# A change to a kernel

A Trainium2 kernel in raw Bass. Each change is traced through the code before it is run; then its result is given, and at the end why.

## The inputs

From the reference program:

~~~python
D_MODEL = 1024
BATCH = 1
SEQ = 256
DEPTH = 2
MIX_WIDTH = D_MODEL
M_HEADS = 4
M_HEAD_DIM = (MIX_WIDTH // 2) // M_HEADS
M_WIDTH = M_HEADS * M_HEAD_DIM
A_HEADS = 8
A_HEAD_DIM = (MIX_WIDTH - M_WIDTH) // A_HEADS
A_WIDTH = A_HEADS * A_HEAD_DIM
D_FF = 4 * D_MODEL
CONV_WIDTH = 5
M_CHUNK = 64
DILATED_PATTERNS = ((128, 1), (512, 4), (2048, 16))
BAND_BLOCK = 64
ROPE_THETA = 10000.0
NORM_EPS = 1e-6
NEG_INF = -1e30
IN_SPLITS = (M_WIDTH, M_WIDTH, M_WIDTH, M_WIDTH, 2 * M_HEADS, 2 * M_HEADS, A_WIDTH, A_WIDTH, A_WIDTH)
IN_WIDTH = 4 * M_WIDTH + 4 * M_HEADS + 3 * A_WIDTH
N_MIXERS = 2
POOL_WINDOWS = (2, 4, 8, 16)
POOL_GROUPS = len(POOL_WINDOWS)
POOL_GROUP_DIM = D_MODEL // POOL_GROUPS
N_HEADS = 16
N_KV_GROUPS = 4
HEADS_PER_GROUP = N_HEADS // N_KV_GROUPS
HEAD_DIM = D_MODEL // N_HEADS
Q_DIM = N_HEADS * HEAD_DIM
KV_DIM = N_KV_GROUPS * HEAD_DIM
N_BRANCHES = 3
IN_PROJ_DIM = Q_DIM + 2 * N_BRANCHES * KV_DIM + N_BRANCHES * N_HEADS
CMP_STRIDE = 16
def setup_inputs(seed=0):
    out = dict(first_inputs(seed))
    for name, value in second_inputs(seed + 1).items():
        if name != "x":
            out[name + "_2"] = value
    return out
def setup_inputs(seed=0):
    import zlib
    import numpy as np
    out = dict(_drawn_inputs(seed))
    spreads = {}
    factors = {'gate_i_b': 8.0,
     'head_norm_g': 3.848,
     'nsa_pe_k_2': 8.0,
     'nsa_w1_k_2': 3.085,
     'nsa_w2_k_2': 3.171,
     'nsa_pe_v_2': 3.909}
    for name, (base, spread) in spreads.items():
        noise = np.random.default_rng([zlib.crc32(name.encode()), seed]).standard_normal(out[name].shape)
        drawn = base * np.exp(spread * noise) if base else spread * noise
        out[name] = __import__('jax').numpy.asarray(drawn.astype(out[name].dtype))
    for name, factor in factors.items():
        out[name] = (out[name] * factor).astype(out[name].dtype)
    return out
~~~

## The kernel

This version passes the check below. Parts that the changes do not touch are left out, as marked.

~~~python
import math
from contextlib import ExitStack
import numpy as np
import concourse.bass as bass
from concourse import mybir
F32 = mybir.dt.float32
F32R = mybir.dt.float32r
I32 = mybir.dt.int32
ALU = mybir.AluOpType
ACT = mybir.ActivationFunctionType
AX = mybir.AxisListType
P = 128
S = 256
D = 1024
KB = D // P
# ... lines 16 to 21 left out
FE = 3584
# ... lines 23 to 26 left out
    def add(name, a):
        nonlocal n
        a = np.asarray(a, np.float32).reshape(P, -1)
        at[name] = (n, a.shape[1])
        parts.append(a)
        n += a.shape[1]
# ... lines 33 to 67 left out
class Op:
    def __init__(self, eng, fn, waits, part):
        self.eng, self.fn, self.waits, self.part = eng, fn, waits, part
        self.used = self.own = False
        self.extra = 0
        self.unit = None
        self.sem = self.value = None
class Mark:
    def __init__(self, sem, value):
        self.sem, self.value = sem, value
class End:
    def __init__(self, part, eng):
        self.part, self.eng = part, eng
        self.sem = self.value = None
def flat(w):
    return [v for u in w for v in flat(u)] if isinstance(w, (list, tuple)) else [w]
class Queues:
    def __init__(self, nc, sems):
        self.nc, self.sems = nc, sems
        self.parts = ["first"]
        self.part = "first"
        self.q = {}
        self.last = {}
        self.dcount = {}
        self.ends = []
    def enter(self, part):
        self.part = part
        self.parts.append(part)
        self.last = {}
    def end(self, name, eng):
        m = End(name, eng)
        self.ends.append(m)
        return m
    def add(self, eng, fn, waits, chain, own=None):
        ws = []
        for w in waits:
            ws += flat(w)
        ws = [w for w in ws if w is not None]
        prev = self.last.get(eng)
        if chain and prev is not None:
            ws.append(prev)
        for w in ws:
            if isinstance(w, Op):
                w.used = True
        op = Op(eng, fn, ws, self.part)
        if own is not None:
            op.sem, op.value, op.own = own[0], own[1], True
        self.q.setdefault((self.part, eng), []).append(op)
        if chain:
            self.last[eng] = op
        return op
    def pe(self, fn, *w, own=None):
        return self.add("tensor", fn, w, False, own)
    def v(self, fn, *w):
# ... lines 122 to 127 stand in the diff
        return Mark(sem, n)
    def number(self):
        count = {}
        after = {}
        for part in self.parts:
            side = part[1] if isinstance(part, tuple) else None
# ... lines 134 to 157 stand in the diff
            count = ends
            for m in self.ends:
                if m.part == (part[0] if side is not None else part):
                    m.sem, m.value = self.sems[m.eng], count.get(m.eng, 0)
    def emit(self, e, eng, part, seen):
        for op in self.q.get((part, eng), []):
            if op.unit is not None and op.unit >= self.n_units:
                continue
            need = {}
            for w in op.waits:
                if seen.get(w.sem, 0) < w.value:
                    need[w.sem] = max(need.get(w.sem, 0), w.value)
            for sem, value in need.items():
                e.wait_ge(sem, value)
                seen[sem] = value
            ins = op.fn(e)
            if ins is not None and (op.used or op.own):
                ins.then_inc(op.sem, 1 + op.extra)
class Banks:
# ... lines 177 to 183 left out
    def give(self, b, *ops):
        self.free[b] = list(ops)
def build(nc, d, out, tables):
    at, cons_cols, pool_cols = tables
    with ExitStack() as ctx:
        def sem(name):
# ... lines 190 to 196 stand in the diff
        LO = sb("LO", NHL * UNIT, F32R)
        cons = sb("cons", cons_cols)
        par = sb("par", 240)
        bcs = sb("bcs", 2 * D)
        X = sb("X", 2 * D)[:].rearrange("p (t n) -> p t n", t=2)
        XTH = sb("XTH", KB * S, F32R)[:].rearrange("p (k s) -> p k s", k=KB)
        XTL = sb("XTL", KB * S, F32R)[:].rearrange("p (k s) -> p k s", k=KB)
# ... lines 204 to 206 left out
        EPS = sb("EPS", 2)
        TMP2 = sb("TMP2", 512)
        AR = sb("AR", 16416)
        flag = sb("flag", N_EXP, I32)
        s_ring = [sem(f"s_ring{i}") for i in range(NSLOT)]
        s_bc = [sem(f"s_bc{i}") for i in range(2)]
        s_x2, s_id = sem("s_x2"), sem("s_id")
        s_x, s_c, s_p, s_out = sem("s_x"), sem("s_c"), sem("s_p"), sem("s_out")
        s_hi, s_lo, s_use = sem("s_hi"), sem("s_lo"), sem("s_use")
# ... lines 216 to 222 left out
        def sm(n):
            a = small[0]
            if a + n > 512:
                a = 0
            small[0] = a + n
            return SML[:, a:a + n]
# ... lines 229 to 231 left out
        held = []
        late = []
        def split(u):
            def sizes():
                src, k, n = units[u]
                return k * n
            def hi(e):
                if u >= len(units):
                    return None
                n = sizes()
                r, h = (u % NSLOT) * UNIT, (u % NHL) * UNIT
                return e.activation(HI[:, h:h + n], ring[:, r:r + n], ACT.Copy)
            def lo(e):
                if u >= len(units):
                    return None
                n = sizes()
                r, h = (u % NSLOT) * UNIT, (u % NHL) * UNIT
                return e.tensor_tensor(LO[:, h:h + n], ring[:, r:r + n],
                                       HI[:, h:h + n].bitcast(F32), ALU.subtract)
            loaded = Mark(s_ring[u % NSLOT], 16 * (u // NSLOT + 1))
            used = Mark(s_use, u - NHL + 1)
            q.add("scalar", hi, (loaded, used), False, own=(s_hi, u + 1)).unit = u
            q.add("vector", lo, (Mark(s_hi, u + 1),), False, own=(s_lo, u + 1)).unit = u
# ... lines 255 to 262 stand in the diff
                units.append((src, k, n))
            if u == 0:
                for v in range(AHEAD):
                    split(v)
            held.append(u + AHEAD)
            if not defer:
                flush()
            h = (u % NHL) * UNIT
            view = lambda t: t[:, h:h + k * n].rearrange("p (k n) -> p k n", k=k)
            return view(HI), view(LO), Mark(s_lo, u + 1), (s_use, u + 1)
# ... lines 273 to 282 left out
        def of(ready, t):
            return ready[t] if isinstance(ready, dict) else ready
        def gemm_cols(w, a, b, nt, ready, swap=0, major=False, mid=None, banks=None):
            n = b - a
            kk = 4 if n > 256 else 8
# ... lines 288 to 290 left out
            def part(k0, t):
                hv, lv, mk, own = us[k0 // kk]
                _, bank, fr = banks[t]
                ts = slice((t ^ swap) * P, (t ^ swap) * P + P)
                return q.pe(group3(bank[:, 0:n], [
                    (XTH[:, k0 + k, ts], XTL[:, k0 + k, ts], hv[:, k, :], lv[:, k, :])
                    for k in range(kk)], k0 == 0, k0 + kk == KB),
# ... lines 298 to 304 stand in the diff
                    get(k0)
                for t in range(nt):
                    for k0 in range(0, KB, kk):
# ... lines 308 to 313 stand in the diff
                    for t in range(nt):
                        ops[t] = part(k0, t)
                    for f in (mid or {}).get(k0 // kk, ()):
                        f()
            return [(bk[0], bk[1][:, 0:n], ops[t]) for t, bk in enumerate(banks)]
        def gemm_rows(w, a, kb, hb, nt, acc, start, stop, ready, major=False):
            us, ops = [], {}
            def part(k0, t):
                hv, lv, mk, own = us[k0 // 2]
                ts = slice(t * P, t * P + P)
                for nh in range(2):
                    bk = acc[t * 2 + nh]
                    ns = slice(nh * 512, nh * 512 + 512)
                    first = start and k0 == 0
                    ops[t * 2 + nh] = q.pe(group3(psum[:, bk, :], [
                        (HTH[:, hb, k0 + k, ts], HTL[:, hb, k0 + k, ts], hv[:, k, ns],
                         lv[:, k, ns]) for k in range(2)], first, stop and k0 + 2 == kb),
                        ready, mk, acc_free[bk] if first else None,
                        own=own if (t, nh) == (nt - 1, 1) else None)
            def get(k0):
                us.append(unit(w[a + k0 * P:a + (k0 + 2) * P, :].rearrange("(k p) n -> p k n", p=P),
                               2, D, major and k0 + 2 == kb))
            if major:
# ... lines 337 to 346 left out
            return [ops[i] for i in sorted(ops)]
        bc_n = [0]
        bc_free = [None] * 2
        def bcast(src, n):
            i = bc_n[0] % 2
            bc_n[0] += 1
            dst = bcs[:, i * D:i * D + n]
# ... lines 354 to 379 left out
        BA = [4, 5, 6, 7]
# ... lines 381 to 388 left out
        def bc3(ap, n, axis=2):
            a = ap.unsqueeze(axis)
            sh = list(a.shape)
            sh[axis] = n
            return a.to_broadcast(sh)
        def to_cols(src, dst, nblk, ready):
            for tt in range(2):
                for k0 in range(0, nblk, 4):
# ... lines 397 to 402 left out
                    pv = bank.rearrange("p (k s) -> p k s", k=4)
# ... lines 404 to 407 left out
        def split_tile(src, tt, ready):
            op = None
            for k0 in range(0, KB, 4):
# ... lines 411 to 416 left out
                pv = bank.rearrange("p (k s) -> p k s", k=4)
# ... lines 418 to 424 left out
        def split_both(rows, ready):
            done = {}
            def tile(t):
                done[t] = split_tile(lambda k: rows[:, t, k * P:(k + 1) * P], t, ready[t])
            tile(0)
            late.append(lambda: tile(1))
            return done
        ROWS = AR[:, 0:2048].rearrange("p (t n) -> p t n", t=2)
        def norm(kind, g, b, source, cols=True, loaded=None):
# ... lines 434 to 436 left out
            stat, ops = {}, {}
            dst = ROWS if kind == "rms" and cols else X
            def gather(t):
                st = sm(12) if kind == "ln" else sm(2)
                for nh in range(2):
                    o = source(t, nh)
                    xs = X[:, t, nh * 512:nh * 512 + 512]
# ... lines 444 to 449 left out
            def apply(t):
                st, o = stat[t]
                x, r, mv = X[:, t, :], sm(1), sm(2)
                if kind == "ln":
                    o = q.v(lambda e: e.bn_aggr(mv, st), o)
                    o = q.a(lambda e: e.activation(r, mv[:, 1:2], ACT.Sqrt, bias=EPS[:, 0:1]), o)
                    q.v(lambda e: e.scalar_tensor_tensor(x, x, mv[:, 0:1], gv, ALU.subtract,
                                                         ALU.mult), mg)
                    q.v(lambda e: e.reciprocal(r, r), o)
                    ops[t] = q.v(lambda e: e.scalar_tensor_tensor(x, x, r, bv, ALU.mult, ALU.add),
                                 mb)
                else:
                    o = q.v(lambda e: e.tensor_tensor(mv[:, 0:1], st[:, 0:1], st[:, 1:2], ALU.add), o)
                    o = q.a(lambda e: e.activation(r, mv[:, 0:1], ACT.Sqrt, scale=1.0 / D,
                                                   bias=EPS[:, 1:2]), o)
                    q.v(lambda e: e.reciprocal(r, r), o)
                    ops[t] = q.v(lambda e: e.scalar_tensor_tensor(
                        dst[:, t, :], x, r, gv, ALU.mult, ALU.mult), mg)
            def turn(t):
                if cols:
                    done[t] = split_tile(lambda k: dst[:, t, k * P:(k + 1) * P], t, ops[t])
# ... lines 471 to 473 left out
            flush()
            gather(1)
            turn(0)
            apply(1)
            late.append(lambda: turn(1))
            bdone(gi, ops[1])
            if kind == "ln":
# ... lines 481 to 496 stand in the diff
            for nh in range(2):
                for tt, r in enumerate(gemm_cols(w, nh * 512, nh * 512 + 512, 2, yt_ready,
                                                 major=True, banks=[BA[nh], BA[2 + nh]])):
                    out[(tt, nh)] = r
            def source(tt, nh):
                k, bank, o = out[(tt, nh)]
                xs = X[:, tt, nh * 512:nh * 512 + 512]
                op = q.v(lambda e: e.scalar_tensor_tensor(
                    xs, xs, alpha, bank, ALU.mult, ALU.add), o)
# ... lines 506 to 509 left out
        def network(nt, chunks, wu, second, wd, acc, ready, swap=0, mid=None):
# ... lines 511 to 513 left out
            def up(c):
# ... lines 515 to 517 left out
                for tt, (k, bank, o) in enumerate(
                        gemm_cols(wu, a, a + n, nt, ready, swap, nt == 2 and c == 0)):
# ... lines 520 to 523 left out
                    parts.append(op)
                    if not second:
                        op = q.v(lambda e, g=g: e.tensor_tensor(g, g, g, ALU.mult), op)
                        hh[(c, tt)] = op
                if second:
                    for tt, (k, bank, o) in enumerate(
                            gemm_cols(wu, second + a, second + a + n, nt, ready, swap)):
                        g = GS[:, hb, tt, 0:n]
                        op = q.v(lambda e, g=g, bank=bank: e.tensor_tensor(g, g, bank, ALU.mult),
# ... lines 533 to 535 left out
            def turn(c):
                a, n = chunks[c]
                hb = c % 2
                nb = n // P
                for tt in range(nt):
# ... lines 541 to 547 left out
                    pv = bank[:, 0:n].rearrange("p (j s) -> p j s", j=nb)
# ... lines 549 to 581 left out
        def softmax_block(bank, nk, nh, mask, cnt, scale, W, fr_b, o):
            pv = bank.rearrange("p (h k) -> p h k", h=nh)
            w3 = W.rearrange("p (h k) -> p h k", h=nh)
            mx, l = sm(nh), sm(nh)
            rd = q.v(lambda e: e.scalar_tensor_tensor(w3, pv, scale, bc3(mask, nh, 1),
# ... lines 587 to 594 left out
        def transposed_block(blocks, PT, o, fr_pt):
            b, bank, fr = B4.take()
            nb = len(blocks)
# ... lines 598 to 605 left out
        def attention(nblk, qT, kz, v, mask, causal, W4, PT2, obanks, ready, heads, mid=None):
# ... lines 607 to 610 left out
            def weigh(n):
                qt, b = todo[n]
                nk = P if (causal and qt == 0) else S
                L = res[qt][0]
                k, bank, fr = B4.take()
                o = mms(k, bank[:, 0:2 * nk], [(qT[:, b, qt * P:(qt + 1) * P],
                                                kz(b)[:, :, 0:nk])], ready, fr)
                W = W4[:, n % 4, 0:2 * nk]
                w3 = W.rearrange("p (h k) -> p h k", h=2)
                nm = sm(2)
                rd = q.v(lambda e: e.scalar_tensor_tensor(
                    w3, bank[:, 0:2 * nk].rearrange("p (h k) -> p h k", h=2), 0.125,
                    bc3(mask[:, qt, 0:nk], 2, 1), ALU.mult, ALU.add), o, wfree[n % 4])
                B4.give(k, rd)
                o = q.v(lambda e: e.tensor_reduce(nm, w3, AX.X, ALU.max, negate=True))
                for h in range(2):
                    o2 = q.a(lambda e, h=h: e.activation(
                        w3[:, h, :], w3[:, h, :], ACT.Exp, bias=nm[:, h:h + 1],
                        accum_out=L[:, 2 * b + h:2 * b + h + 1]), o)
                probs[n] = W, nk // P, o2
# ... lines 631 to 636 left out
            def gather(n):
                qt, b = todo[n]
                kt = probs[n][1]
                for h in range(2):
# ... lines 641 to 644 left out
                    last = mms(ob, psum[:, ob, col:col + 64],
# ... lines 646 to 660 left out
        def hybrid(l, source):
# ... lines 662 to 664 left out
            A = lambda a, n: AR[:, a:a + n]
# ... lines 666 to 668 left out
            kz = A(2080, 2048).rearrange("p (b h s) -> p b h s", b=4, h=2)
            qk = A(2080, 2048).rearrange("p (b s) -> p b s", b=8)
            mv, mo = two(A(4128, 1024)), two(A(5152, 1024))
# ... lines 672 to 675 left out
            Y = two(A(10272, 2048))
# ... lines 677 to 679 left out
            HM = Y[:, :, 0:512]
            TM = A(15392, 1024)
# ... lines 682 to 691 left out
            def conv(part):
# ... lines 693 to 704 left out
                for j in range(part * 4, part * 4 + 4):
                    q.v(lambda e, j=j: e.tensor_scalar(
                        qk[:, j, :], pad[:, j, 0:S], cw[:, l, j, 0:1], None, ALU.mult), c, m_p)
                    for k in range(1, 5):
                        o2 = q.v(lambda e, j=j, k=k: e.scalar_tensor_tensor(
# ... lines 710 to 736 left out
            conv_done, qk_op = conv(1)
# ... lines 738 to 751 left out
            o = q.v(lambda e: e.tensor_tensor(CC, G[:, :, 0:8], BB, ALU.subtract))
            cc_op = o
            for tt, (k, bank, o) in enumerate(gemm_cols(w_in, 1536, 2048, 2, xr)):
                mo_op = q.a(lambda e, tt=tt, bank=bank: e.activation(
                    mo[:, tt, :], bank, ACT.Sigmoid), o)
# ... lines 757 to 766 left out
            for qt in range(2):
                for hp in range(2):
                    b, bank, fr = B4.take()
                    def sc(e, qt=qt, hp=hp, bank=bank):
                        for h in range(2):
                            hd = hp * 2 + h
                            ins = e.matmul(bank[:, h * S:(h + 1) * S],
# ... lines 774 to 780 stand in the diff
                    B4.give(b, qs_op)
            todo = [(dr, qt) for dr in range(2) for qt in range(2)]
            ranges = ((0, P), (0, S), (0, S), (P, S))
            wf, ptf = [None, None], [None, None]
            logw, multiplied, turned = {}, {}, {}
            def weigh(n):
                dr, qt = todo[n]
                k0, k1 = ranges[n]
                nk = k1 - k0
                cbb = BA[dr * 2:dr * 2 + 2]
                if qt == 0:
                    def cb(e):
                        for h in range(4):
                            ins = e.matmul(
                                psum[:, cbb[h // 2], (h % 2) * S:(h % 2) * S + S],
                                lhsT=ident[0:8, dr * 4 + h:dr * 4 + h + 1].to_broadcast([8, P]),
                                rhs=CT, start=True, stop=True)
                        return ins
                    cbo[dr] = q.pe(cb, ct_op, acc_free[cbb[0]], acc_free[cbb[1]])
                mask = C2("mask_b" if dr else "mask_f")
                W = W2[:, n % 2, 0:4 * nk]
                w3 = W.rearrange("p (h k) -> p h k", h=4)
                nm, en = sm(4), sm(4)
                for hp in range(2):
                    pv = psum[:, cbb[hp], :].rearrange("p (h k) -> p h k", h=2)
                    acc_free[cbb[hp]] = q.v(lambda e, hp=hp, pv=pv: e.tensor_tensor(
                        w3[:, hp * 2:hp * 2 + 2, :], pv[:, :, k0:k1],
                        bc3(mask[:, qt, k0:k1], 2, 1), ALU.add), cbo[dr], wf[n % 2])
                o = q.v(lambda e: e.tensor_reduce(nm, w3, AX.X, ALU.max, negate=True))
                o3 = q.v(lambda e: e.tensor_tensor(
                    en, nm, BB[:, qt, dr * 4:dr * 4 + 4], ALU.subtract))
                for h in range(4):
                    o2 = q.a(lambda e, h=h: e.activation(
                        w3[:, h, :], w3[:, h, :], ACT.Exp, bias=nm[:, h:h + 1]), o)
                o3 = q.a(lambda e: e.activation(en, en, ACT.Exp), o3)
                logw[n] = W, w3, en, o3
            def products(n):
                dr, qt = todo[n]
                k0, k1 = ranges[n]
                W, w3, en, o3 = logw[n]
                den, ad = sm(4), sm(4)
                qv = qks[:, qt, :].rearrange("p (h k) -> p h k", h=4)
                for h in range(4):
                    w_op = q.v(lambda e, h=h: e.scalar_tensor_tensor(
                        w3[:, h, :], w3[:, h, :], 1.0, qv[:, h, k0:k1], ALU.mult, ALU.mult,
                        accum_out=den[:, h:h + 1]), o3, qs_op)
                q.v(lambda e: e.scalar_tensor_tensor(ad, den, -1.0, den, ALU.mult, ALU.max))
                q.v(lambda e: e.tensor_tensor(en, en, ad, ALU.max))
                q.v(lambda e: e.reciprocal(en, en))
                multiplied[n] = w_op
# ... lines 831 to 843 left out
            def gather(n):
# ... lines 845 to 859 left out
                hm = HM[:, qt, :].rearrange("p (h k) -> p h k", h=4)
                if dr == 0:
                    r = q.v(lambda e: e.tensor_tensor(hm, ov, bc3(en, P), ALU.mult), o)
                else:
                    tm = TM[:, 0:512].rearrange("p (h k) -> p h k", h=4)
                    r = q.v(lambda e: e.tensor_tensor(tm, ov, bc3(en, P), ALU.mult), o)
                    q.v(lambda e: e.tensor_tensor(hm, hm, tm, ALU.add))
# ... lines 867 to 870 left out
            weigh(0)
            mids = {2064: {0: stage((products, 0))},
                    2576: {0: stage((turn, 0), (products, 1)), 1: stage((gather, 0))}}
            for dst, c0 in ((aq, 2064), (ak, 2576)):
                for tt, (k, bank, o) in enumerate(gemm_cols(w_in, c0, c0 + 512, 2, xr, mid=mids[c0])):
                    rd, aop = rope(bank.rearrange("p (h c) -> p h c", h=8),
                                   dst[:, tt, :].rearrange("p (h c) -> p h c", h=8), 8,
                                   C2("cos")[:, tt, :], C2("sin")[:, tt, :], TM[:, 0:512], o, m_c)
                    B4.give(k, rd)
                weigh(1 + (c0 > 2064))
            for tt, (k, bank, o) in enumerate(gemm_cols(
                    w_in, 3088, 3600, 2, xr,
# ... lines 883 to 895 stand in the diff
                def go(e, tt=tt, bank=bank):
                    for j in range(4):
                        ins = e.transpose(bank[:, j * P:(j + 1) * P], ak[:, tt, j * P:(j + 1) * P],
                                          ident)
                    return ins
                t = q.pe(go, aop, fr)
                pv = bank.rearrange("p (k s) -> p k s", k=4)
# ... lines 903 to 927 stand in the diff
                ob = (BA[0], BA[2])[qt]
                y_ops[qt] = acc_free[ob] = q.v(lambda e: e.tensor_tensor(
                    Y[:, qt, 512:1024].rearrange("p (h c) -> p h c", h=8),
# ... lines 931 to 937 stand in the diff
            if l == 1:
                load_pool(xop)
            last = network(2, [(c * 512, 512) for c in range(8)], d["w_up"][l], 0, d["w_down"][l],
                           BA, xr)
            return residual(1.0, last)
        pool_in = {}
        def load_pool(ready):
            for name, a, n, src in (("sc", 8704, D, d["pool_scale_2"][0].partition_broadcast(P)),
                                    ("pm", 10752, 2048, d["poolm"])):
                pool_in[name] = AR[:, a:a + n], q.dma("gpsimd", s_p, AR[:, a:a + n], src, ready)
            pw = AR[:, 6656:8704].rearrange("p (g n) -> p g n", g=8)
            pool_in["pw"] = pw, q.dma("gpsimd", s_c, pw, d["pool_w_2"][0].rearrange(
                "g (c p) n -> p (g c) n", p=P), ready)
        def pool_layer(source):
            ready = list(norm("rms", d["final_g"], None, source, False)[0].values())
            sc, ms = pool_in["sc"]
# ... lines 954 to 957 left out
            for kp in range(4):
                b, bank, fr = B4.take()
                def go(e, kp=kp, bank=bank):
                    for h in range(2):
                        k = kp * 2 + h
                        for jt in range(2):
                            ins = e.matmul(bank[:, h * S:(h + 1) * S],
                                           lhsT=X[:, jt, k * P:(k + 1) * P], rhs=pm[:, jt, k // 2, :],
                                           start=jt == 0, stop=jt == 1)
                    return ins
                o = q.pe(go, ready, mk, fr)
# ... lines 969 to 984 left out
            def mixed(tt, nh):
                b, bank, o = outs[(tt, nh)]
                t = AR[:, 4096:4608]
                xs = X[:, tt, nh * 512:nh * 512 + 512]
                r = q.v(lambda e: e.tensor_tensor(t, bank, sc[:, nh * 512:nh * 512 + 512],
                                                  ALU.mult), o, ms)
                B4.give(b, r)
                return q.v(lambda e: e.scalar_tensor_tensor(xs, xs, ALPHA, t, ALU.mult, ALU.add))
            xc, _ = norm("ln", d["ln_g_2"][0, 0], d["ln_b_2"][0, 0], mixed)
# ... lines 994 to 999 stand in the diff
            two = lambda r: r.rearrange("p (t n) -> p t n", t=2)
            Q = two(A(0, 2048))
            KZ = [A(0, 2048).rearrange("p (g h s) -> p g h s", g=4, h=2),
                  A(2048, 2048).rearrange("p (g h s) -> p g h s", g=4, h=2)]
            KR = [two(A(8192, 1024)), two(A(9216, 1024))]
# ... lines 1005 to 1007 left out
            Y = two(A(8192, 2048))
# ... lines 1009 to 1011 left out
            TM = A(14336, 1024)
# ... lines 1013 to 1016 left out
            VBD = A(15744, 256).rearrange("p (g c) -> p g c", g=4)
# ... lines 1018 to 1021 left out
            for nh in range(2):
                for tt, (k, bank, o) in enumerate(gemm_cols(
                        w_in, nh * 512, nh * 512 + 512, 2, xc, major=nh == 0)):
                    rd, q_op = rope(bank.rearrange("p (h c) -> p h c", h=8),
                                    Q[:, tt, nh * 512:nh * 512 + 512].rearrange("p (h c) -> p h c", h=8),
                                    8, C2("cos")[:, tt, :], C2("sin")[:, tt, :], TM[:, 0:512], o)
# ... lines 1028 to 1036 left out
            qt_op = to_cols(lambda tt, k: Q[:, tt, k * P:(k + 1) * P],
                            lambda k0, nb, tt: qT[:, k0:k0 + nb, tt * P:(tt + 1) * P], 8,
                            [q_op, c_op])
            for kind, a in enumerate((1536, 2048)):
                for tt, (k, bank, o) in enumerate(gemm_cols(w_in, a, a + 512, 2, xc)):
                    kd = dup(KR[kind][:, tt, :])
                    rd, o2 = rope(bank[:, 0:256].rearrange("p (h c) -> p h c", h=4),
# ... lines 1044 to 1053 left out
            def both(hv, lv, src, *w):
                h = q.a(lambda e: e.activation(hv, src, ACT.Copy), *w)
                return q.v(lambda e: e.tensor_tensor(lv, src, hv.bitcast(F32), ALU.subtract), h)
            for kind in range(2):
                pe3 = bc3(PR(("pek", "pev")[kind]), 2)
                both(CBH[:, kind, :, 60:62], CBL[:, kind, :, 60:62], pe3, m_p, gt_op)
                for gp in range(2):
# ... lines 1061 to 1070 left out
                    pv = bank.rearrange("p (g n r c) -> p g n r c", g=2, n=16, r=8)
                    todo = []
                    for c in range(2):
                        ps = slice(64 * c, 64 * c + 64)
                        for a in range(2):
                            cv = [z[ps, kind, 8 * a:8 * a + 8, gp * 30:gp * 30 + 30].rearrange(
                                "p r (g n) -> p r g n", g=2) for z in (CBH, CBL)]
                            src = pv[ps, :, a:a + 15, :, c].rearrange("p g n r -> p r g n")
                            todo.append((cv, src))
                    for cv, src in todo:
                        h = q.a(lambda e, cv=cv, src=src: e.activation(cv[0], src, ACT.Copy), t)
                    for cv, src in todo:
                        cb_op = q.v(lambda e, cv=cv, src=src: e.tensor_tensor(
                            cv[1], src, cv[0].bitcast(F32), ALU.subtract), h)
# ... lines 1085 to 1091 stand in the diff
                        for g in range(4):
                            ins = e.transpose(bank[:, g * P:(g + 1) * P],
                                              KR[kind][:, tt, g * P:(g + 1) * P], ident)
                        return ins
                    t = q.pe(go, k_op, fr)
                    pv = bank.rearrange("p (k s) -> p k s", k=4)
# ... lines 1098 to 1104 stand in the diff
            z_op = q.v(lambda e: e.memset(VBD, 0.0))
            for kind, (w1n, w2n, pen) in enumerate((("nsa_w1_k_2", "nsa_w2_k_2", "pek"),
                                                    ("nsa_w1_v_2", "nsa_w2_v_2", "pev"))):
                w1h, w1l, mk, own1 = unit(d[w1n][0].rearrange("(r p) n -> p r n", p=P), 16, P)
                w2h, w2l, mk2, own2 = unit(d[w2n][0].unsqueeze(1), 1, 64)
# ... lines 1110 to 1119 left out
                pc = sm(1)
# ... lines 1121 to 1154 left out
            for qt in range(2):
                b, bank, fr = B4.take()
                def sc(e, qt=qt, bank=bank):
# ... lines 1158 to 1179 left out
                for xp in range(2):
# ... lines 1181 to 1188 left out
                    for x in range(2):
                        yv = Y[:, qt, :].rearrange("p (g x c) -> p g x c", g=4, x=4)[:, :, xp * 2 + x, :]
                        glv = gl.rearrange("p (g x) -> p g x", g=4)[:, :, xp * 2 + x]
                        y_op = q.v(lambda e, yv=yv, glv=glv, bank=bank, x=x: e.tensor_tensor(
                            yv, bank[:, x * 256:x * 256 + 256].rearrange("p (g c) -> p g c", g=4),
                            bc3(glv, 64), ALU.mult), o)
                    B4.give(b, y_op)
            y_ops = {}
            for kind in range(2):
                def heads(qt, L, last, kind=kind):
                    q.v(lambda e: e.reciprocal(L, L), last)
                    q.v(lambda e: e.tensor_tensor(
                        L, L, GT[:, qt, :].rearrange("p (h b) -> p h b", b=3)[:, :, 1 + kind],
                        ALU.mult))
                    for hb in range(2):
                        ob = BA[qt * 2 + hb]
                        tm = TM[:, 0:512].rearrange("p (h c) -> p h c", h=8)
                        acc_free[ob] = q.v(lambda e, ob=ob, hb=hb, tm=tm: e.tensor_tensor(
                            tm, psum[:, ob, :].rearrange("p (h c) -> p h c", h=8),
                            bc3(L[:, hb * 8:hb * 8 + 8], 64), ALU.mult), last)
                        y_ops[qt] = q.v(lambda e, hb=hb: e.tensor_tensor(
                            Y[:, qt, hb * 512:hb * 512 + 512], Y[:, qt, hb * 512:hb * 512 + 512],
                            TM[:, 0:512], ALU.add))
                attention(8, qT, lambda b, kind=kind: KZ[kind][:, b // 2, :, :],
                          lambda i, h, kind=kind: V[kind][:, i, (h // 4) * 64:(h // 4) * 64 + 64],
                          C2("mask_f"), True, W4, PT2, [BA[0:2], BA[2:4]],
# ... lines 1215 to 1220 stand in the diff
        SEL = A_(2816, 16).rearrange("p (t n) -> p t n", t=2)
        CMB = A_(2832, 16).rearrange("p (t n) -> p t n", t=2)
        POS = A_(2848, 16).rearrange("p (t n) -> p t n", t=2)
        LG = A_(2864, 16).rearrange("p (t n) -> p t n", t=2)
        EQ = A_(2880, 128)
# ... lines 1226 to 1231 left out
        def route(xc):
            for tt, (k, bank, o) in enumerate(gemm_cols(
                    d["moe_router_2"][0], 0, 8, 2, xc, major=True)):
# ... lines 1235 to 1237 left out
            for tt in range(2):
                lg = LG[:, tt, :]
                a = bc3(lg, 8, 1)
                b = bc3(lg, 8, 2)
# ... lines 1242 to 1246 left out
                q.v(lambda e, m3=m3: e.tensor_tensor(m3, bc3(idx, 8, 1), bc3(idx, 8, 2), ALU.is_lt))
                q.v(lambda e, m2=m2, m3=m3: e.tensor_tensor(m2, m2, m3, ALU.mult))
                q.v(lambda e, m=m, m2=m2: e.tensor_tensor(m, m, m2, ALU.add))
                q.v(lambda e, m=m, tt=tt: e.tensor_reduce(RK[:, tt, :], m, AX.X, ALU.add))
                q.v(lambda e, tt=tt: e.tensor_scalar(SEL[:, tt, :], RK[:, tt, :], 1.5, None, ALU.is_lt))
                mx, s = sm(1), sm(1)
                q.v(lambda e, lg=lg, mx=mx: e.tensor_reduce(mx, lg, AX.X, ALU.max))
                o = q.v(lambda e, lg=lg, mx=mx, tt=tt: e.tensor_scalar(
                    CMB[:, tt, :], lg, mx, None, ALU.subtract))
                o = q.a(lambda e, tt=tt: e.activation(CMB[:, tt, :], CMB[:, tt, :], ACT.Exp), o)
                q.v(lambda e, tt=tt: e.tensor_tensor(CMB[:, tt, :], CMB[:, tt, :], SEL[:, tt, :],
                                                     ALU.mult), o)
# ... lines 1259 to 1298 left out
        def fetch(x, st, half, *ready):
            hs = slice(half * P, half * P + P)
            for k0 in range(0, KB, 4):
# ... lines 1302 to 1311 left out
                pv = bank.rearrange("p (k s) -> p k s", k=4)
# ... lines 1313 to 1334 left out
        def expert(x, nt, ready):
# ... lines 1336 to 1340 left out
            free = [ready]
            before_last = Mark(s_use, unit_n[0])
            def before():
                if x > 0:
                    free.append(scatter(x - 1, 0, pair(x - 1), [ready, before_last]))
                if x + 1 < N_EXP:
                    lists(x + 1)
            def residue():
                for tt in range(2):
                    q.v(lambda e, tt=tt: e.scalar_tensor_tensor(
                        YA[:, tt, :], X[:, tt, :], ALPHA, YA[:, tt, :], ALU.mult, ALU.add))
# ... lines 1352 to 1357 left out
            last = network(nt, [(c * 512, 512) for c in range(7)], d["moe_w_gu_2"][0, x], FE,
                           d["moe_w_down_2"][0, x], acc, done, half, mid)
            flush()
            if nt == 2:
                scatter(x, 1, pair(x + 1), last)
        def settle(name):
            ends = [q.end(name, "vector"), q.end(name, "scalar"), q.end(name, "tensor")]
            for b in range(8):
                B4.free[b] = ends
                acc_free[b] = ends
            return ends
        q.v(lambda e: e.memset(EPS[:, 0:1], 1e-5))
        q.v(lambda e: e.memset(EPS[:, 1:2], 1e-6))
        op = hybrid(0, lambda t, nh: m_x[t])
        op = hybrid(1, op)
        op = pool_layer(op)
        op = nsa(op)
        f_op = route(op)
        f_op.used = True
# ... lines 1377 to 1384 stand in the diff
                unit_n[0], B4.n = state
                B4.free = {b: ends for b in range(8)}
                for b in range(8):
                    acc_free[b] = ends
                q.enter((f"expert{x}", side))
                expert(x, side + 1, ends)
            B4.n = 0
            ends = settle(f"expert{x}")
        q.enter("last")
        x7 = {}
        def scattered(t, nh):
            x, acc, done = N_EXP - 1, pair(N_EXP - 1), [ends, Mark(s_use, unit_n[0])]
# ... lines 1397 to 1403 left out
            return q.v(lambda e: e.tensor_tensor(X[:, t, ns], YA[:, t, ns], bank, ALU.add), o)
        outs, op = norm("ln", d["ln_g_2"][1, 1], d["ln_b_2"][1, 1], scattered, False)
        q.part = "first"
        for u, (src, k, n) in enumerate(units):
            i = u % NSLOT
            q.dma("sync", s_ring[i], ring[:, i * UNIT:i * UNIT + k * n].rearrange(
                "p (k n) -> p k n", k=k), src, Mark(s_lo, u - NSLOT + 1))
        for t in range(2):
            q.dma("sync", s_out, out[0, t * P:(t + 1) * P, :], X[:, t, :], outs[t])
# ... lines 1413 to 1415 left out
        def run(eng, e):
            seen = {}
            branches = eng in ("tensor", "vector", "scalar")
            q.emit(e, eng, "first", seen)
            if branches:
                e.wait_ge(f_op.sem, f_op.value)
# ... lines 1422 to 1475 left out
~~~

## The check

Each version is built for the chip and then run in the instruction-level simulator with its race detector on. The run must end, and the outputs must be finite and agree with the reference within bounds. A version can fail by a data race, a semaphore race, a deadlock, NaN or inf, wrong values, a read of memory that it has not written, or a refusal by the build. The simulator fills memory that was never written with NaN and refuses most reads of bytes that still belong to an earlier tile.

## Change 1, to the kernel above

~~~diff
--- before.py
+++ after.py
@@ -122,6 +122,8 @@
         return self.add("vector", fn, w, True)
     def a(self, fn, *w):
         return self.add("scalar", fn, w, True)
+    def p(self, fn, *w):
+        return self.add("gpsimd", fn, w, False)
     def dma(self, eng, sem, out, in_, *w):
         n = self.dcount[sem] = self.dcount.get(sem, 0) + 16
         self.add(eng, lambda e: e.dma_start(out, in_).then_inc(sem, 16), w, False)
@@ -134,24 +136,25 @@
             if side is None or side == 0:
                 base = dict(count)
             ends = {}
-            for eng in ("tensor", "vector", "scalar"):
+            for eng in ("tensor", "vector", "scalar", "gpsimd"):
                 n = base.get(eng, 0)
                 ops = [o for o in self.q.get((part, eng), []) if not o.own]
-                if ops:
+                if ops and eng != "gpsimd":
                     ops[-1].used = True
                 for op in ops:
                     if op.used:
                         n += 1
                         op.sem, op.value = self.sems[eng], n
                 ends[eng] = n
-                if side is not None:
+                if side is not None and ops:
                     after[(part, eng)] = (ops[-1], n)
             if side == 1:
                 for eng in ends:
                     hi = max(ends[eng], first_ends[eng])
                     for p in ((part[0], 0), part):
-                        op, n = after[(p, eng)]
-                        op.extra = hi - n
+                        if (p, eng) in after:
+                            op, n = after[(p, eng)]
+                            op.extra = hi - n
                     ends[eng] = hi
             elif side == 0:
                 first_ends = dict(ends)
@@ -190,7 +193,8 @@
             return ctx.enter_context(nc.semaphore(name))
         def sb(name, cols, dt=F32, rows=P):
             return ctx.enter_context(nc.sbuf_tensor(name, [rows, cols], dt))
-        q = Queues(nc, {e: sem(f"s_{e}") for e in ("tensor", "vector", "scalar")})
+        q = Queues(nc, {e: sem(f"s_{e}") for e in ("tensor", "vector", "scalar",
+                                                             "gpsimd")})
         psum = ctx.enter_context(nc.psum_tensor("psum", [P, 8, 512], F32))
         ring = sb("ring", NSLOT * UNIT)
         HI = sb("HI", NHL * UNIT, F32R)
@@ -255,8 +259,9 @@
         def flush():
             while held:
                 split(held.pop(0))
-        def unit(src, k, n, defer=False):
-            flush()
+        def unit(src, k, n, defer=False, keep=False):
+            if not keep:
+                flush()
             u = unit_n[0]
             unit_n[0] += 1
             if u == len(units):
@@ -298,7 +303,7 @@
                     of(ready, t), mk, fr if k0 == 0 else None, own=own if t == nt - 1 else None)
             def get(k0):
                 us.append(unit(w[k0 * P:(k0 + kk) * P, a:b].rearrange("(k p) n -> p k n", p=P),
-                               kk, n, major and k0 + kk == KB))
+                               kk, n, major, major and k0 > 0))
             ops = {}
             if major:
                 for k0 in range(0, KB, kk):
@@ -308,6 +313,8 @@
                         ops[t] = part(k0, t)
                     while late:
                         late.pop(0)()
+                    while t == 0 and len(held) > 1:
+                        split(held.pop(0))
             else:
                 for k0 in range(0, KB, kk):
                     get(k0)
@@ -481,16 +488,16 @@
                 bdone(bi, ops[1])
             return (done if cols else ops), ops[1]
         def rope(src, dst, nh, cos, sin, tmp, *ready):
-            s1, s2 = src[:, :, 0:32], src[:, :, 32:64]
             o1, o2 = dst[:, :, 0:32], dst[:, :, 32:64]
             t = tmp[:, 0:nh * 64].rearrange("p (h c) -> p h c", h=nh)
-            cb, nb = bc3(cos, nh, 1), bc3(sin, nh, 1)
-            q.v(lambda e: e.tensor_tensor(o1, s1, cb, ALU.mult), *ready)
-            q.v(lambda e: e.tensor_tensor(o2, s2, cb, ALU.mult))
-            q.v(lambda e: e.tensor_tensor(t[:, :, 0:32], s2, nb, ALU.mult))
-            last = q.v(lambda e: e.tensor_tensor(t[:, :, 32:64], s1, nb, ALU.mult))
-            q.v(lambda e: e.tensor_tensor(o1, o1, t[:, :, 0:32], ALU.subtract))
-            op = q.v(lambda e: e.tensor_tensor(o2, o2, t[:, :, 32:64], ALU.add))
+            def all4(ap):
+                return ap.rearrange("p h (x c) -> p h x c", x=2)
+            def rep4(ap):
+                return ap.unsqueeze(1).unsqueeze(1).to_broadcast([P, nh, 2, 32])
+            q.v(lambda e: e.tensor_tensor(all4(dst), all4(src), rep4(cos), ALU.mult), *ready)
+            last = q.v(lambda e: e.tensor_tensor(all4(t), all4(src), rep4(sin), ALU.mult))
+            q.v(lambda e: e.tensor_tensor(o1, o1, t[:, :, 32:64], ALU.subtract))
+            op = q.v(lambda e: e.tensor_tensor(o2, o2, t[:, :, 0:32], ALU.add))
             return last, op
         def project_out(w, yt_ready, alpha):
             out = {}
@@ -774,7 +781,7 @@
                                            lhsT=qk[:, hd, qt * P:(qt + 1) * P],
                                            rhs=qk[:, 4 + hd, :], start=True, stop=True)
                         return ins
-                    o = q.pe(sc, qk_op, fr)
+                    o = sc_done = q.pe(sc, qk_op, fr)
                     qs_op = q.a(lambda e, qt=qt, hp=hp, bank=bank: e.activation(
                         qks[:, qt, hp * 512:(hp + 1) * 512], bank, ACT.Copy,
                         scale=1.0 / math.sqrt(128.0)), o, conv_done)
@@ -883,13 +890,12 @@
                     mid={0: stage((turn, 1), (products, 2)), 1: stage((gather, 1))})):
                 av_op = q.a(lambda e, tt=tt, bank=bank: e.activation(av[:, tt, :], bank, ACT.Copy), o)
                 B4.give(k, av_op)
-            weigh(3)
             qt_op = to_cols(lambda tt, k: aq[:, tt, k * P:(k + 1) * P],
                             lambda k0, nb, tt: qT[:, k0:k0 + nb, tt * P:(tt + 1) * P], 4, aop)
             turn(2)
-            products(3)
+            weigh(3)
             gather(2)
-            z_op = q.v(lambda e: e.memset(kz, 0.0), qs_op)
+            z_op = q.p(lambda e: e.memset(kz, 0.0), sc_done)
             kz_ops = []
             for tt in range(2):
                 b, bank, fr = B4.take()
@@ -903,25 +909,31 @@
                 kz_ops.append(q.a(lambda e, tt=tt, pv=pv: e.activation(
                     kz[0:64, :, 0, tt * P:(tt + 1) * P], pv[0:64], ACT.Copy), t, z_op))
                 kz_ops.append(q.v(lambda e, tt=tt, pv=pv: e.tensor_copy(
-                    kz[64:128, :, 1, tt * P:(tt + 1) * P], pv[64:128]), t))
+                    kz[64:128, :, 1, tt * P:(tt + 1) * P], pv[64:128]), t, z_op))
                 B4.give(b, *kz_ops[-2:])
+            products(3)
             turn(3)
             gather(3)
             gi, hg, mg = bcast(d["head_norm_g"][l], 512)
+            hn = sm(8)
             def head_norm(qt):
                 hm = HM[:, qt, :].rearrange("p (h k) -> p h k", h=4)
                 tm = TM[:, 0:512].rearrange("p (h k) -> p h k", h=4)
-                ss = sm(4)
                 q.v(lambda e: e.tensor_tensor(tm, hm, hm, ALU.mult))
-                o = q.v(lambda e: e.tensor_reduce(ss, tm, AX.X, ALU.add))
-                o = q.a(lambda e: e.activation(ss, ss, ACT.Sqrt, scale=1.0 / P, bias=EPS[:, 1:2]), o)
-                q.v(lambda e: e.reciprocal(ss, ss), o)
-                q.v(lambda e: e.tensor_tensor(hm, hm, bc3(ss, P), ALU.mult))
+                q.v(lambda e: e.tensor_reduce(hn[:, qt * 4:qt * 4 + 4], tm, AX.X, ALU.add))
                 o = q.v(lambda e: e.tensor_tensor(HM[:, qt, :], HM[:, qt, :], hg, ALU.mult),
                         mg, mo_op)
-                q.v(lambda e: e.tensor_tensor(
-                    Y[:, qt, 0:512], HM[:, qt, :], mo[:, qt, :], ALU.mult))
                 bdone(gi, o)
+                return q.v(lambda e: e.tensor_tensor(
+                    HM[:, qt, :], HM[:, qt, :], mo[:, qt, :], ALU.mult))
+            def head_scale():
+                o = head_norm(1)
+                o = q.a(lambda e: e.activation(hn, hn, ACT.Sqrt, scale=1.0 / P, bias=EPS[:, 1:2]), o)
+                q.v(lambda e: e.reciprocal(hn, hn), o)
+                for qt in range(2):
+                    hm = HM[:, qt, :].rearrange("p (h k) -> p h k", h=4)
+                    q.v(lambda e, hm=hm, qt=qt: e.tensor_tensor(
+                        hm, hm, bc3(hn[:, qt * 4:qt * 4 + 4], P), ALU.mult))
             y_ops = {}
             def heads(qt, L, last):
                 q.v(lambda e: e.reciprocal(L, L), last)
@@ -931,7 +943,7 @@
                     psum[:, ob, :].rearrange("p (h c) -> p h c", h=8), bc3(L, 64), ALU.mult), last)
             attention(4, qT, lambda b: kz[:, b, :, :], lambda i, h: av[:, i, h * 64:h * 64 + 64],
                             C2("mask_a"), False, W4, PT2, [[BA[0]], [BA[2]]], [kz_ops, av_op, qt_op], heads,
-                      {1: lambda: head_norm(0), 4: lambda: head_norm(1)})
+                      {4: lambda: head_norm(0), 7: head_scale})
             yt = split_both(Y, y_ops)
             xo = project_out(d["w_out"][l], yt, 1.0)
             xr, xop = norm("rms", d["norm2_g"][l], None, xo)
@@ -994,6 +1006,7 @@
             chunks = [(c * 512, min(512, FF2 - c * 512)) for c in range(6)]
             last = network(2, chunks, d["ffn_w_gu_2"][0], FF2, d["ffn_w_down_2"][0], BA, xc)
             return norm("ln", d["ln_g_2"][0, 1], d["ln_b_2"][0, 1], residual(ALPHA, last))[0]
+        cleared = []
         def nsa(xc):
             w_in = d["nsa_w_in_2"][0]
             A = lambda a, n: AR[:, a:a + n]
@@ -1085,7 +1098,7 @@
                     B4.give(b, cb_op)
             kz_ops = []
             for kind in range(2):
-                z_op = q.v(lambda e, kind=kind: e.memset(KZ[kind], 0.0), qt_op)
+                z_op = q.p(lambda e, kind=kind: e.memset(KZ[kind], 0.0), qt_op)
                 for tt in range(2):
                     b, bank, fr = B4.take()
                     def go(e, kind=kind, tt=tt, bank=bank):
@@ -1098,7 +1111,7 @@
                     kz_ops.append(q.a(lambda e, kind=kind, tt=tt, pv=pv: e.activation(
                         KZ[kind][0:64, :, 0, tt * P:(tt + 1) * P], pv[0:64], ACT.Copy), t, z_op))
                     kz_ops.append(q.v(lambda e, kind=kind, tt=tt, pv=pv: e.tensor_copy(
-                        KZ[kind][64:128, :, 1, tt * P:(tt + 1) * P], pv[64:128]), t))
+                        KZ[kind][64:128, :, 1, tt * P:(tt + 1) * P], pv[64:128]), t, z_op))
                     B4.give(b, *kz_ops[-2:])
             q.v(lambda e: e.memset(HID, 0.0))
             q.v(lambda e: e.memset(KZC, 0.0))
@@ -1215,6 +1228,7 @@
                           [kz_ops, v_op, qt_op] if kind == 0 else list(y_ops.values()), heads)
             yt = split_both(Y, y_ops)
             xo = project_out(d["nsa_w_out_2"][0], yt, ALPHA)
+            cleared.append(q.p(lambda e: e.memset(YA, 0.0), yt[0]))
             return norm("ln", d["ln_g_2"][1, 0], d["ln_b_2"][1, 0], xo)[0]
         A_ = lambda a, n: AR[:, a:a + n]
         YA = A_(0, 2048).rearrange("p (t n) -> p t n", t=2)
@@ -1377,8 +1391,7 @@
         lists(0)
         turn_lists(0)
         fetch(0, 0, 0, pl_done[0])
-        q.v(lambda e: e.memset(YA, 0.0))
-        ends = settle("first")
+        ends = settle("first") + cleared
         for x in range(N_EXP):
             state = unit_n[0], B4.n
             for side in range(2):
~~~

### Trace

1. Hunks in order.
 - `q.p`: gpsimd ops, unchained.
 - `number()`: gpsimd counted, `after` filled only when `ops` is non-empty.
 - New semaphore `s_gpsimd`.
 - `unit(..., keep)` and `gemm_cols`: with `major`, both units defer their split, and all but one are popped after t == 0.
 - `rope`: six vector ops become four.
 - `sc_done` names the last q·k matmul group.
 - hybrid: `weigh(3)` and `products(3)` move; the `kz` memset moves to gpsimd.
 - head norm: one `hn = sm(8)`, scale applied last, mids {1, 4} become {4, 7}.
 - nsa: both `KZ` memsets on gpsimd; the `YA` memset moves there too, waiting on `yt[0]`.
 - Before the experts, `ends = settle("first") + cleared`.

2. Numbering. Gpsimd DMAs enter the same queue with `own` False. Is one counted wrongly? `q.dma` returns a `Mark`, so `used` stays False, and `if ops and eng != "gpsimd"` keeps the last op from being forced. Only waited memsets get n + 1. With no used gpsimd op on either side, `hi - n` is 0. Missing keys are guarded by `if (p, eng) in after`. For the other engines both sides have ops, so balancing is unchanged. Each memset increments its semaphore from the engine instruction itself, which is a completion signal. Numbering closes.

3. Split order. For a 512-column major gemm, kk = 4 gives units u and u+1. `get(0)` flushes old splits and holds u+AHEAD; `get(4)` has keep and holds u+1+AHEAD. At t = 0 both parts are queued, `late` runs, then one split is popped; t = 1 follows with one held. A hang would need unit u+1's own split to be behind the late tile, which is the case only if AHEAD is 1. The constants are in omitted lines. With AHEAD 2, the popped split is u+2, not needed by these parts. Its `used` mark is u+3-NHL; for NHL 3 that is use of unit u-1, already queued. The remaining split u+3 marks use of u, incremented at t = nt-1 before the next `unit` flushes it. For the second `project_out` call or the second nsa call, `get(0)` flushes before any part that uses u+3. Router: kk = 8, a single held split, nothing popped. Expert: `flush()` ends the part, so from expert 1 on the sides start with equal `held`. No cycle is visible.

4. `rope`. `all4(src)` is [128, nh, 2, 32]; `rep4(cos)` takes [128, 32] to [128, 1, 1, 32] and broadcasts to the same shape. t[0:32] = s1·sin, t[32:64] = s2·sin. Then o1 = s1·cos - t[32:64] and o2 = s2·cos + t[0:32], the same as before. One PSUM input per vector instruction, as the Trainium skill's PSUM page requires. `last` is the final bank reader, so `B4.give` is right. Chaining makes each vector op wait on its predecessor.

5. hybrid `kz` = A(2080, 2048), exactly `qk`'s bytes. Does the memset overtake a reader? Readers printed are the four `sc` groups; `sc_done` is the last, and the tensor page says matmuls complete in program order. `sc` waited for `qk_op`, hence the writes behind it. Both `kz_ops` halves now wait `z_op`, which is needed on vector now that the memset left its chain. Attention waits `kz_ops`. The memset starts earlier than before; other tenants of columns 2080 to 4127 would be in omitted lines, while `mv` starts at 4128. On the printed lines this closes. GpSimd touches only SBUF here.

6. `weigh(3)` after `turn(2)`: it writes W2 slot 1 with `wf[1]`, last read by the earlier `turn(1)`; `turn(2)` uses slot 0. `products(3)` precedes `turn(3)`. `weigh(3)` still precedes `gather(2)`.

7. Head norm arithmetic. `hn` sums HM² before HM is multiplied by `hg` and `mo`; the final scale is 1/sqrt(mean + eps). Products commute, so values agree to rounding. Y[:, qt, 0:512] is HM itself, so writing HM supplies Y. `hn` occupies 8 of 512 small columns; attention takes only a few dozen before `head_scale`, so the ring does not come round. Both `tm` uses are chained vector ops.

8. Who orders `head_scale` against the transposes of Y? `split_both(Y, y_ops)` makes tile 0 wait on `y_ops[0]`, set by `heads(0)`. Previously `head_norm(0)` at mid 1 preceded that op on vector. Now the scaling of row block 0 comes at mid 7, likely after `heads(0)`, so `y_ops[0]` alone may not cover it. The second route is queue order: the tile 0 transposes sit behind `gather(7)` on TensorE, and that product waits for the transposed probabilities of item 7. If their copy is a vector op queued after mid 7, the copy's increment follows `head_scale` by the chain, and tile 0 is ordered through it. The attention loop and the copy's engine are in omitted lines. W4 with four slots suggests `weigh` runs ahead of turn and gather, with mid 7 at the last `weigh`, before the last turn. Exp already fills scalar, which makes a vector copy plausible. The suspicion is neither closed nor proved. Tile 1 is safe: `heads(1)` comes last on vector under that loop shape.

9. nsa `KZ`. KZ[0] is Q's bytes; `qt_op` follows the last transpose of Q. KZ[1] is A(2048, 2048); the old vector memset also stood behind `cb_op` by the chain, the new one does not. A buffer of the compression projection there would be overwritten early, but its address is in omitted lines. CBH and CBL stay live past the old memsets, so they cannot lie there. No printed conflict. Both copy halves wait `z_op`.

10. `YA` = columns 0 to 2047, last used as KZ[0] by attention kind 0. `yt[0]` follows transposes queued after all attention matmuls, so these reads have finished. The `ln` norm writes X, not ROWS; printed route buffers start at 2816. `cleared` joins `ends`, so expert 0's waits on `ends` include the memset, and later vector work inherits it through TensorE. The list adds an Op, which `flat` accepts.

11. Gpsimd queue blocking. Each memset waits only on ops emitted earlier in program order, so DMAs queued behind it are delayed, with no cycle.

12. Weighing. No certain fault appears in the printed lines. The foremost possible fault is a race on Y[:, 0, 0:512] between `head_scale` and tile 0 (step 8), then early clearing of KZ[1] (step 9). The riskiest new access is `head_scale`'s late write; for a pass it rests on `gather(7)` standing before the transposes and waiting on vector work after mid 7. The forecast is a pass, with a race as the main alternative.

Verdict before the run: it passes the check (chance of passing: 64 in 100).

### Result

The version failed with a data race.

~~~text
RaceCondition: Single-core race (core 0)
READ(AR) without proper synchronization with prior op WRITE(AR) which is DVE instruction #177, but this READ is only synchronized with DVE instructions through #175.
Prior Instruction I-21515 : DVE TensorTensor wait:S[s_vector]>=159 out=[dt.float32@AR_set+10272:[[16416, 128], [1, 512]]] in=[dt.float32@AR_set+10272:[[16416, 128], [1, 512]], dt.float32@SML_set+202:[[512, 128], [1, 4], [0, 128]]] op=AluOpType.mult  update:S[s_vector]++1
Current Instruction I-1692 :  PE Matmult wait:S[s_vector]>=153 out=[dt.float32@psum_set+1024:[[4096, 128], [1, 128]]] in=[dt.float32@cons_set:[[2690, 128], [1, 128]], dt.float32@AR_set+10272:[[16416, 128], [1, 128]]] start_tensor_calc=True stop_tensor_calc=True is_transpose=True tile_size=(128, 128) tile_position=(0, 0) 
~~~

## Trying a fix

Step 8 found this race. Instruction #177, the write to AR+10272 scaled by SML+202, is `head_scale`'s product for qt 0; the PE transpose reads those columns and is synchronized only through #175. `heads(0)` recorded `y_ops[0]` earlier. `head_scale` must record its own writes there.

~~~diff
--- before.py
+++ after.py
@@ -933,5 +933,5 @@
                 for qt in range(2):
                     hm = HM[:, qt, :].rearrange("p (h k) -> p h k", h=4)
-                    q.v(lambda e, hm=hm, qt=qt: e.tensor_tensor(
+                    y_ops[qt] = q.v(lambda e, hm=hm, qt=qt: e.tensor_tensor(
                         hm, hm, bc3(hn[:, qt * 4:qt * 4 + 4], P), ALU.mult))
             y_ops = {}
~~~

Tile 0 now waits for the scaling of its own rows, and the vector chain puts `heads(0)` before that op. `heads(1)`, likely called later, overwrites entry 1 with a vector op that follows the scaling. The scaling needs nothing from the transposes, so no cycle appears. The main risk is a hidden second fault: the early gpsimd memset of `KZ[1]`, the deferred splits, or the `YA` clear. That risk is moderate, and a pass is likelier. Chance of passing: 75 in 100.

The patched version passed the check.

The patched version passed, so the run bears out that tile 0 lacked a wait on the scaling; it was not run on a chip. The patch cures the fault, adds no needless order and keeps the rest of the change. "`head_scale` must record its own writes there" is too strong: a separate wait handed to `split_both` would also do. That `heads(1)` is called later was a guess at left-out lines, but either order is safe, since entry 1 keeps the later op of the vector chain.

## Why change 1 failed

The deciding rule is the message's: a read on one engine needs a wait that covers the last write on another. The Trainium skill (Architecture) says that engines run in parallel and that unsynchronised access to the same memory is a real hazard. Before the change, both norms sat at mids 1 and 4, likely ahead of the `heads` ops that tile 0 and tile 1 wait for, so the vector chain covered them. On a chip the transposes could read unscaled or half-written columns (not run).

The trace in hindsight. Step 8 reached the exact pair and quoted the weak guard, `y_ops[0]`, then left it open on an assumption: that the transposed probabilities of item 7 are copied by a vector op queued after mid 7, so that `gather(7)` would carry the order to TensorE. No printed line shows that copy, and the message refutes the route: the transpose, queued after all of attention, is covered only through DVE #175, so no wait before it carried the scaling. "Exp already fills scalar" is no evidence of the copy's engine. Step 12 then let this unproved route carry a pass. The printed code strongly suggested that the direct wait had gone stale, though the attention loop is left out: the change moves the last write to `Y[:, 0, 0:512]` from mid 1 to mid 7 and leaves `split_both(Y, y_ops)` untouched. A write moved past its only named guard should have ranked as the likely failure.

The early clear of `KZ[1]` in step 9 stands unchanged in the patched version, so the simulator raised nothing there; that settles nothing about the chip.

To carry over. When a write is moved later in a staged loop, check that the cross-engine reader still waits, directly or through other ops, for that write or for an op ordered after it. Do not count an unprinted indirect ordering as closing the gap.
